# A change to a kernel

A Trainium2 kernel in Tile. Each change is traced through the code before it is run; then its result is given, and at the end why.

## The inputs

From the reference program:

~~~python
D_MODEL = 1024
BATCH = 1
SEQ = 256
DEPTH = 1
N_HEADS = 8
HEAD_DIM = D_MODEL // N_HEADS
ATTN_WIDTH = N_HEADS * HEAD_DIM
CONV_WIDTH = D_MODEL
CONV_KERNEL = 31
MOBA_BLOCK = 256
MOBA_TOPK = 3
Q_CHUNK = 64
D_FF = -(-8 * D_MODEL // (3 * 256)) * 256
EPS = 1e-6
IN_SPLITS = (CONV_WIDTH, CONV_WIDTH, ATTN_WIDTH, ATTN_WIDTH, ATTN_WIDTH, D_MODEL, D_MODEL)
IN_WIDTH = sum(IN_SPLITS)
kernel_name = 'hybrid_conformer_conv_moba_swiglu'
_first_inputs = setup_inputs
_narrow_inputs = setup_inputs
_drawn_inputs = setup_inputs
def setup_inputs(seed: int = 0) -> dict:
    key = jax.random.key(seed)
    ks = jax.random.split(key, 20)
    f32 = jnp.float32
    def nrm(k, shape, fan_in):
        return jax.random.normal(k, shape, f32) * (fan_in ** -0.5)
    def gain(k, shape):
        return 1.0 + 0.01 * jax.random.normal(k, shape, f32)
    def bias(k, shape):
        return 0.01 * jax.random.normal(k, shape, f32)
    return {
        'x': jax.random.normal(ks[0], (BATCH, SEQ, D_MODEL), f32),
        'norm1_g': gain(ks[1], (DEPTH, D_MODEL)),
        'w_in': nrm(ks[2], (DEPTH, D_MODEL, IN_WIDTH), D_MODEL),
        'dw_w': nrm(ks[3], (DEPTH, CONV_KERNEL, CONV_WIDTH), CONV_KERNEL),
        'dw_b': bias(ks[4], (DEPTH, CONV_WIDTH)),
        'conv_ln_g': gain(ks[5], (DEPTH, CONV_WIDTH)),
        'conv_ln_b': bias(ks[6], (DEPTH, CONV_WIDTH)),
        'w_conv_out': nrm(ks[7], (DEPTH, CONV_WIDTH, D_MODEL), CONV_WIDTH),
        'q_norm_g': gain(ks[8], (DEPTH, HEAD_DIM)),
        'k_norm_g': gain(ks[9], (DEPTH, HEAD_DIM)),
        'w_attn_out': nrm(ks[10], (DEPTH, ATTN_WIDTH, D_MODEL), ATTN_WIDTH),
        'w_out': nrm(ks[11], (DEPTH, D_MODEL, D_MODEL), D_MODEL),
        'norm2_g': gain(ks[12], (DEPTH, D_MODEL)),
        'w_ffn_gate': nrm(ks[13], (DEPTH, D_MODEL, D_FF), D_MODEL),
        'w_ffn_up': nrm(ks[14], (DEPTH, D_MODEL, D_FF), D_MODEL),
        'w_ffn_down': nrm(ks[15], (DEPTH, D_FF, D_MODEL), D_FF),
    }
def setup_inputs(seed=0):
    import zlib
    import numpy as np
    out = dict(_first_inputs(seed))
    spreads = {}
    factors = {'norm1_g': 8.0,
     'dw_b': 7.615,
     'conv_ln_g': 8.0,
     'conv_ln_b': 8.0,
     'q_norm_g': 8.0,
     'k_norm_g': 8.0,
     'norm2_g': 8.0}
    for name, (base, spread) in spreads.items():
        noise = np.random.default_rng([zlib.crc32(name.encode()), seed]).standard_normal(out[name].shape)
        drawn = base * np.exp(spread * noise) if base else spread * noise
        out[name] = __import__('jax').numpy.asarray(drawn.astype(out[name].dtype))
    for name, factor in factors.items():
        out[name] = (out[name] * factor).astype(out[name].dtype)
    return out
def setup_inputs(seed=0):
    out = dict(_narrow_inputs(seed))
    wider = {'dw_b': 4.81, 'conv_ln_g': 7.59, 'conv_ln_b': 7.52, 'norm2_g': 4.64}
    for name, times in wider.items():
        mean = out[name].mean()
        out[name] = (mean + times * (out[name] - mean)).astype(out[name].dtype)
    return out
def setup_inputs(seed=0):
    import zlib
    import numpy as np
    out = dict(_drawn_inputs(seed))
    spreads = {}
    factors = {}
    for name, (base, spread) in spreads.items():
        noise = np.random.default_rng([zlib.crc32(name.encode()), seed]).standard_normal(out[name].shape)
        drawn = base * np.exp(spread * noise) if base else spread * noise
        out[name] = __import__('jax').numpy.asarray(drawn.astype(out[name].dtype))
    for name, factor in factors.items():
        out[name] = (out[name] * factor).astype(out[name].dtype)
    return out
~~~

## The kernel

This version passes the check below. Lines that stand in the diff are not repeated here, as marked.

~~~python
# ... lines 1 to 3 stand in the diff
from concourse import mybir
from concourse.masks import make_identity
# ... lines 6 to 11 stand in the diff
P = 128
D = 1024
S = 256
T = S // P
H = 8
KC = 31
FF = 2816
KD = D // P
KF = FF // P
CW = 512
G = 2
EPS = 1e-6
BIG = 1e30
N_DW = KD * KC
C_G1, C_DB, C_LG, C_LB, C_G2 = (N_DW + KD * i for i in range(5))
# ... lines 27 to 36 stand in the diff
    cst = ctx.enter_context(tc.tile_pool(name="cst", bufs=1))
    wp = ctx.enter_context(tc.tile_pool(name="wp", bufs=1))
    t8 = ctx.enter_context(tc.tile_pool(name="t8", bufs=2))
    sm = ctx.enter_context(tc.tile_pool(name="sm", bufs=2))
# ... lines 41 to 121 stand in the diff
                       allow_small_or_imprecise_dtypes=True)
# ... lines 123 to 348 stand in the diff
    from concourse.bass_utils import run_bass_kernel_spmd
    def cols(w):
        k, n = w.shape
        return w.reshape(k // (G * P), G, P, n // CW, CW).transpose(3, 0, 2, 1, 4)
    def vec(v):
        return v.reshape(-1, P).T
    i = {name: np.asarray(a) for name, a in inputs.items()}
    x = i["x"].reshape(S, D)
    gate, up = i["w_ffn_gate"][0], i["w_ffn_up"][0]
    gu = np.stack([gate.reshape(D, FF // 256, 256), up.reshape(D, FF // 256, 256)], axis=2).reshape(D, 2 * FF)
# ... lines 359 to 369 stand in the diff
        "w_gu": cols(gu),
        "w_dn": cols(i["w_ffn_down"][0]),
    }
    nc = bacc.Bacc("TRN2", target_bir_lowering=False, num_devices=1)
    feed, args = {}, []
    for name, a in arrays.items():
        a = np.ascontiguousarray(a)
        feed[f"in_{name}"] = a
        args.append(nc.dram_tensor(f"in_{name}", a.shape, mybir.dt.from_np(a.dtype), kind="ExternalInput").ap())
    o = nc.dram_tensor("out_0", (S, D), F32, kind="ExternalOutput").ap()
    with tile.TileContext(nc) as tc:
        hybrid_block(tc, *args, o)
    r = run_bass_kernel_spmd(nc, [feed], core_ids=[0])
    return r.results[0]["out_0"].reshape(1, S, D)
~~~

## The check

Each version is built for the chip and then run in the instruction-level simulator with its race detector on. The run must end, and the outputs must be finite and agree with the reference within bounds. A version can fail by a data race, a semaphore race, a deadlock, NaN or inf, wrong values, a read of memory that it has not written, or a refusal by the build. The simulator fills memory that was never written with NaN and refuses most reads of bytes that still belong to an earlier tile. Tile gives a tile its slot at its first write; tiles of one tag take their slots in the order in which the code first writes them, while other ready work may be reordered; a deadlock over slots is found when the kernel is built.

## Change 1, to the kernel above

~~~diff
--- before.py
+++ after.py
@@ -1,3 +1,4 @@
+from collections import defaultdict
 from contextlib import ExitStack
 import concourse.bass as bass
 import concourse.tile as tile
@@ -6,6 +7,7 @@
 from concourse._compat import with_exitstack
 F32 = mybir.dt.float32
 F32R = mybir.dt.float32r
+BF16 = mybir.dt.bfloat16
 AF = mybir.ActivationFunctionType
 ALU = mybir.AluOpType
 PSUM = bass.MemoryType.PSUM
@@ -27,10 +29,16 @@
 C_QG = N_DW + 5 * KD
 C_KG = C_QG + 1
 N_PAR = C_KG + 1
-RAW_BUFS = 6
-SPL_BUFS = 7
-DMA_AHEAD = 12
-SPLIT_AHEAD = 6
+RAW_BUFS = 5
+SPL_BUFS = 8
+AHEAD = 6
+TAPS = 5
+HEAD_STEP = 3
+WARM = 8
+class Chunk:
+    def __init__(self, name, w, lhs, nk, done):
+        self.name, self.w, self.lhs, self.nk, self.done = name, w, lhs, nk, done
+        self.acc = None
 @with_exitstack
 def hybrid_block(ctx: ExitStack, tc: tile.TileContext, x, xT, par, w_in, w_co, w_ao, w_o, w_gu, w_dn, out):
     nc = tc.nc
@@ -41,81 +49,63 @@
     ps = ctx.enter_context(tc.tile_pool(name="ps", bufs=1, space=PSUM))
     early = ctx.enter_context(ExitStack())
     ea = early.enter_context(tc.tile_pool(name="ea", bufs=1))
-    pieces = []
-    for w, order, nk in (
-        (w_in, (2, 0, 3, 1, 4, 6, 8, 5, 7, 9, 10, 11, 12, 13), KD),
-        (w_ao, (0, 1), KD),
-        (w_co, (0, 1), KD),
-        (w_o, (0, 1), KD),
-        (w_gu, range(FF // 256), KD),
-        (w_dn, (0, 1), KF),
-    ):
-        for c in order:
-            pieces += [w[c, g] for g in range(nk // G)]
+    ctx.enter_context(tc.manual_schedule())
+    def bank(name, *shape):
+        return ps.tile([P, *shape], F32, tag="tr", bufs=4, name=name)
+    slots = []
+    jobs, late = defaultdict(list), defaultdict(list)
+    def add(*chunks):
+        n = chunks[0].nk // G
+        parts = [range(n)] if len(chunks) == 1 else [range(n // 2), range(n // 2, n)]
+        for part in parts:
+            for c in chunks:
+                slots.extend((c, g) for g in part)
     raw, hi, lo = {}, {}, {}
-    at = {"dma": 0, "split": 0, "use": 0}
+    at = {"dma": 0, "split": 0}
     def stream_dma(upto):
-        while at["dma"] < min(upto, len(pieces)):
+        while at["dma"] < min(upto, len(slots)):
             i = at["dma"]
+            c, g = slots[i]
             raw[i] = wp.tile([P, G, CW], F32, tag="raw", bufs=RAW_BUFS, name=f"raw{i}")
-            nc.sync.dma_start(raw[i], pieces[i])
+            nc.sync.dma_start(raw[i], c.w[g])
             at["dma"] += 1
     def stream_split(upto):
-        while at["split"] < min(upto, len(pieces)):
+        while at["split"] < min(upto, len(slots)):
             i = at["split"]
-            stream_dma(i + 1)
             hi[i] = wp.tile([P, G, CW], F32R, tag="whi", bufs=SPL_BUFS, name=f"whi{i}")
             lo[i] = wp.tile([P, G, CW], F32R, tag="wlo", bufs=SPL_BUFS, name=f"wlo{i}")
             r = raw.pop(i)
             nc.scalar.copy(hi[i], r)
             nc.vector.tensor_sub(lo[i], r, hi[i].bitcast(F32))
             at["split"] += 1
-    side = []
-    def drain(n):
-        for _ in range(min(n, len(side))):
-            side.pop(0)()
-    def chunk(lhs, nk, per_piece=0, t_outer=False):
-        xh, xl = lhs
-        acc = [ps.tile([P, CW], F32, tag="mm", bufs=4, name=f"mm{at['use']}_{t}") for t in range(T)]
-        n = nk // G
-        first = at["use"]
-        mine = []
-        for g in range(n):
-            i = first + g
-            stream_dma(i + DMA_AHEAD)
-            stream_split(i + SPLIT_AHEAD)
-            if not t_outer:
-                for j in range(G):
-                    k = g * G + j
-                    for t in range(T):
-                        mm(acc[t], xh, xl, i, j, k, t, nk)
-                hi.pop(i), lo.pop(i)
-            drain(per_piece)
-        at["use"] += n
-        return acc
-    def mm(a, xh, xl, i, j, k, t, nk):
-        tok = slice(t * P, (t + 1) * P)
-        nc.tensor.matmul(a, xh[:, k, tok], hi[i][:, j, :], start=(k == 0), stop=False)
-        nc.tensor.matmul(a, xh[:, k, tok], lo[i][:, j, :], start=False, stop=False)
-        nc.tensor.matmul(a, xl[:, k, tok], hi[i][:, j, :], start=False, stop=(k == nk - 1))
     def pair(name):
         return (
             t8.tile([P, KD, S], F32R, tag="t8h", name=name + "h"),
             t8.tile([P, KD, S], F32R, tag="t8l", name=name + "l"),
         )
+    def mm3(c, i, g, t):
+        xh, xl = c.lhs()
+        tok = slice(t * P, (t + 1) * P)
+        for j in range(G):
+            k = g * G + j
+            nc.tensor.matmul(c.acc[t], xh[:, k, tok], hi[i][:, j, :], start=(k == 0), stop=False)
+            nc.tensor.matmul(c.acc[t], xh[:, k, tok], lo[i][:, j, :], start=False, stop=False)
+            nc.tensor.matmul(c.acc[t], xl[:, k, tok], hi[i][:, j, :], start=False, stop=(k == c.nk - 1))
     prm = cst.tile([P, N_PAR], F32, name="prm")
     nc.scalar.dma_start(prm, par)
     xt = ea.tile([P, KD, S], F32, tag="vs", name="xt")
-    nc.sync.dma_start(xt[:, 0:2, :], xT[:, 0:2, :])
-    stream_dma(1)
-    nc.sync.dma_start(xt[:, 2:8, :], xT[:, 2:8, :])
-    stream_dma(5)
     xs = cst.tile([P, T, D], F32, name="xs")
-    nc.scalar.dma_start(xs, x.rearrange("(t p) d -> p t d", p=P))
+    warm = cst.tile([P, CW], BF16, name="warm")
+    nc.vector.memset(warm, 0.0)
+    wps = bank("wps", CW)
+    for _ in range(WARM):
+        nc.tensor.matmul(wps, warm[:, :P], warm, start=True, stop=True)
     ident = cst.tile([P, P], F32, name="ident")
     make_identity(nc, ident)
     mhalf = cst.tile([P, 8], F32, name="mhalf")
     nc.gpsimd.memset(mhalf, -0.5)
+    aT = ea.tile([P, KD, KC - 1 + S], F32, tag="aT", name="aT")
+    nc.gpsimd.memset(aT[:, :, : KC - 1], 0.0)
     dist = cst.tile([P, 3, P], F32, name="dist")
     for b, base in ((0, 0), (1, -P), (2, 0)):
         nc.gpsimd.iota(dist[:, b, :], pattern=[[1, P]], base=base, channel_multiplier=-1,
@@ -123,226 +113,373 @@
     for b in (0, 2):
         nc.gpsimd.affine_select(out=dist[:, b, :], in_=dist[:, b, :], compare_op=ALU.is_ge, fill=-BIG,
                                 base=0, pattern=[[-1, P]], channel_multiplier=1)
-    aT = ea.tile([P, KD, KC - 1 + S], F32, tag="aT", name="aT")
-    nc.gpsimd.memset(aT[:, :, : KC - 1], 0.0)
-    gqs = cst.tile([P, 1], F32, name="gqs")
-    nc.vector.tensor_scalar_mul(gqs, prm[:, C_QG : C_QG + 1], float(P) ** -0.5)
     def rsqrt_mean(o, ss, n, width):
         nc.vector.tensor_scalar(o, ss, 1.0 / n, EPS, op0=ALU.mult, op1=ALU.add)
         nc.gpsimd.tensor_tensor(o, o, mhalf[:, :width], op=ALU.pow)
-    xg = pair("xg")
-    for k in range(KD):
-        g = prm[:, C_G1 + k : C_G1 + k + 1]
-        nc.scalar.activation(xg[0][:, k, :], xt[:, k, :], AF.Copy, scale=g)
-        nc.vector.scalar_tensor_tensor(xg[1][:, k, :], xt[:, k, :], g, xg[0][:, k, :].bitcast(F32),
-                                       op0=ALU.mult, op1=ALU.subtract)
-        if k == 1:
-            stream_split(2)
-    junk = wp.tile([P, D], F32, tag="junk", name="junk")
-    ss = sm.tile([P, T], F32, name="ss")
-    for t in range(T):
-        nc.scalar.activation(junk, xs[:, t, :], AF.Square, accum_out=ss[:, t : t + 1])
+    xg, aoT, yT, mT, hT = {}, {}, {}, {}, {}
     rstd = cst.tile([P, T], F32, name="rstd")
-    rsqrt_mean(rstd, ss, D, T)
+    rhalf = cst.tile([P, T], F32, name="rhalf")
+    rstd2 = cst.tile([P, T], F32, name="rstd2")
+    gqs = cst.tile([P, 1], F32, name="gqs")
     def r1(t):
         return rstd[:, t : t + 1]
-    cacc = ea.tile([P, KD, S], F32, tag="cacc", name="cacc")
+    cacc = {}
+    yt = {}
+    bst = sm.tile([P, T, 4, 6], F32, bufs=1, name="bst")
+    mv = sm.tile([P, T, 2], F32, bufs=1, name="mv")
+    lr = sm.tile([P, T], F32, bufs=1, name="lr")
+    taps = []
     def conv_tap(j, k):
         w = prm[:, j * KC + k : j * KC + k + 1]
         src = aT[:, j, k : k + S]
+        if j not in cacc:
+            both = ea.tile([P, 2, S], F32, tag="cacc", bufs=2, name=f"cacc{j}")
+            cacc[j], cacc[j + 1] = both[:, 0, :], both[:, 1, :]
         if k == 0:
-            nc.vector.tensor_scalar(cacc[:, j, :], src, w, prm[:, C_DB + j : C_DB + j + 1],
+            nc.vector.tensor_scalar(cacc[j], src, w, prm[:, C_DB + j : C_DB + j + 1],
                                     op0=ALU.mult, op1=ALU.add)
         else:
-            nc.vector.scalar_tensor_tensor(cacc[:, j, :], src, w, cacc[:, j, :], op0=ALU.mult, op1=ALU.add)
-    def conv_block(b, gate, up):
+            nc.vector.scalar_tensor_tensor(cacc[j], src, w, cacc[j], op0=ALU.mult, op1=ALU.add)
+    def run_taps(slot, n):
+        for _ in range(min(n, len(taps))):
+            p, k, j = taps.pop(0)
+            conv_tap(2 * p + j, k)
+            if k == KC - 1 and j == 1:
+                jobs[slot + 1].append(lambda p=p: norm_stats(p))
+                if p == KD // 2 - 1:
+                    late[slot + 1].append(norm_scale)
+                    jobs[slot + 2].append(lambda: norm_back(0))
+                    jobs[slot + 3].append(lambda: norm_back(1))
+    def conv_done(p):
+        def done(slot, acc):
+            a = {}
+            def gate():
+                for t in range(T):
+                    sg = sm.tile([P, 256], F32, tag="e0", name=f"csg{p}{t}")
+                    nc.scalar.activation(sg, acc[t][:, :256], AF.Sigmoid, scale=r1(t))
+                    a[t] = sm.tile([P, 256], F32, tag="e1", name=f"ca{p}{t}")
+                    nc.vector.scalar_tensor_tensor(a[t], acc[t][:, 256:], r1(t), sg, op0=ALU.mult, op1=ALU.mult)
+            def turn():
+                tr = bank(f"atr{p}", 2, S)
+                for j in range(2):
+                    for t in range(T):
+                        nc.tensor.transpose(tr[:, j, t * P : (t + 1) * P], a[t][:, j * P : (j + 1) * P], ident)
+                nc.scalar.copy(aT[:, 2 * p : 2 * p + 2, KC - 1 :], tr)
+                taps.extend((p, k, j) for k in range(KC) for j in range(2))
+            jobs[slot + 1].append(gate)
+            jobs[slot + 2].append(turn)
+        return done
+    def norm_stats(p):
+        if not yt:
+            yt[0] = ea.tile([P, T, D], F32, tag="yt", name="yt")
+        tr = bank(f"ytr{p}", T, 256)
         for t in range(T):
-            sg = sm.tile([P, CW], F32, tag="e0", name=f"csg{b}{t}")
-            nc.scalar.activation(sg, gate[t], AF.Sigmoid, scale=r1(t))
-            a = sm.tile([P, CW], F32, tag="e1", name=f"ca{b}{t}")
-            nc.vector.scalar_tensor_tensor(a, up[t], r1(t), sg, op0=ALU.mult, op1=ALU.mult)
-            tr = ps.tile([P, 4, P], F32, tag="tr", bufs=2, name=f"atr{b}{t}")
-            for j in range(4):
-                nc.tensor.transpose(tr[:, j, :], a[:, j * P : (j + 1) * P], ident)
-            o = KC - 1 + t * P
-            nc.scalar.copy(aT[:, 4 * b : 4 * b + 4, o : o + P], tr)
-        for j0 in (0, 2):
-            for k in range(KC):
-                for j in (j0, j0 + 1):
-                    side.append(lambda j=4 * b + j, k=k: conv_tap(j, k))
+            for j in range(2):
+                nc.tensor.transpose(tr[:, t, j * P : (j + 1) * P], cacc[2 * p + j][:, t * P : (t + 1) * P], ident)
+        nc.scalar.copy(yt[0][:, :, p * 256 : (p + 1) * 256], tr)
+        for t in range(T):
+            nc.vector.bn_stats(bst[:, t, p, :], tr[:, t, :])
+    def norm_scale():
+        for t in range(T):
+            nc.vector.bn_aggr(mv[:, t, :], bst[:, t])
+        nc.vector.tensor_scalar_add(lr, mv[:, :, 1], EPS)
+        nc.gpsimd.tensor_tensor(lr, lr, mhalf[:, :T], op=ALU.pow)
+        for t in range(T):
+            nc.vector.tensor_scalar(yt[0][:, t, :], yt[0][:, t, :], mv[:, t, 0:1], lr[:, t : t + 1],
+                                    op0=ALU.subtract, op1=ALU.mult)
+    def norm_back(half):
+        if not yT:
+            yT[0] = pair("y")
+        yh, yl = yT[0]
+        for k2 in (4 * half, 4 * half + 2):
+            tr = bank(f"yb{k2}", 2, S)
+            sl = sm.tile([P, 2, S], F32, tag="u", name=f"sl{k2}")
+            for j in range(2):
+                k = k2 + j
+                for t in range(T):
+                    nc.tensor.transpose(tr[:, j, t * P : (t + 1) * P], yt[0][:, t, k * P : (k + 1) * P], ident)
+                nc.scalar.activation(sl[:, j, :], tr[:, j, :], AF.Silu, bias=prm[:, C_LB + k : C_LB + k + 1],
+                                     scale=prm[:, C_LG + k : C_LG + k + 1])
+            nc.scalar.copy(yh[:, k2 : k2 + 2, :], sl)
+            nc.vector.tensor_sub(yl[:, k2 : k2 + 2, :], sl, yh[:, k2 : k2 + 2, :].bitcast(F32))
+    vs = {}
+    qk = {}
+    def normed(name, b):
+        def done(slot, acc):
+            st = {}
+            def squares():
+                sq = st["sq"] = sm.tile([P, T, 4], F32, tag="sq", name="sq")
+                for t in range(T):
+                    for h in range(4):
+                        junk = sm.tile([P, P], F32, tag="junk", name="junk")
+                        nc.scalar.activation(junk, acc[t][:, h * P : (h + 1) * P], AF.Square, scale=r1(t),
+                                             accum_out=sq[:, t, h : h + 1])
+            def root():
+                m = st["m"] = sm.tile([P, T, 4], F32, tag="m", name="m")
+                rsqrt_mean(m.rearrange("p t h -> p (t h)"), st["sq"].rearrange("p t h -> p (t h)"), P, 8)
+                for t in range(T):
+                    nc.vector.tensor_scalar_mul(m[:, t, :], m[:, t, :], r1(t))
+            def scale():
+                o = qk[name, b] = ea.tile([P, T, CW], F32, tag=name, name=f"{name}{b}")
+                for h in range(4):
+                    for t in range(T):
+                        nc.scalar.activation(o[:, t, h * P : (h + 1) * P], acc[t][:, h * P : (h + 1) * P], AF.Copy,
+                                             scale=st["m"][:, t, h : h + 1])
+            jobs[slot + 1].append(squares)
+            late[slot + 1].append(root)
+            jobs[slot + 2].append(scale)
+        return done
+    def v_done(b):
+        def done(slot, acc):
+            def evac():
+                if not vs:
+                    vs[0] = ea.tile([P, T, D], F32, tag="vs", name="vs")
+                for t in range(T):
+                    nc.scalar.activation(vs[0][:, t, b * CW : (b + 1) * CW], acc[t], AF.Copy, scale=r1(t))
+            jobs[slot + 1].append(evac)
+            for i in range(4):
+                head(slot + 1 + i, slot + 2 + HEAD_STEP * i, 4 * b + i)
+        return done
+    def head(first, slot, h):
+        hs = slice((h % 4) * P, (h % 4 + 1) * P)
+        vh = slice(h * P, (h + 1) * P)
+        halves = ((0, slice(0, 1)), (1, slice(1, 3)))
+        s = {}
+        def turn():
+            tq = bank(f"tq{h}", 4, P)
+            for i, n in enumerate("qk"):
+                for t in range(T):
+                    nc.tensor.transpose(tq[:, 2 * i + t, :], qk[n, h // 4][:, t, hs], ident)
+            s["q"] = sm.tile([P, S], F32, tag="qT", bufs=4, name=f"qT{h}")
+            s["k"] = sm.tile([P, S], F32, tag="kT", bufs=4, name=f"kT{h}")
+            nc.scalar.activation(s["q"], tq[:, 0:2, :], AF.Copy, scale=gqs)
+            nc.scalar.activation(s["k"], tq[:, 2:4, :], AF.Copy, scale=prm[:, C_KG : C_KG + 1])
+        def score():
+            s["bias"] = sm.tile([P, 3, P], F32, tag="bias", name=f"bias{h}")
+            nc.scalar.mul(s["bias"], dist, 2.0 ** (-8.0 * (h + 1) / H))
+            s["sc"] = bank(f"sc{h}", 4, P)
+            nc.tensor.matmul(s["sc"][:, 0, :], s["q"][:, :P], s["k"][:, :P], start=True, stop=True)
+            nc.tensor.matmul(s["sc"][:, 1:3, :], s["q"][:, P:], s["k"], start=True, stop=True)
+        def soft():
+            sx = s["bias"]
+            p = s["p"] = sm.tile([P, 3, P], F32, tag="p", name=f"p{h}")
+            nmx = sm.tile([P, T], F32, tag="nmx", name=f"nmx{h}")
+            den = sm.tile([P, T], F32, tag="den", name=f"den{h}")
+            for t, b in halves:
+                nc.vector.tensor_tensor_reduce(sx[:, b, :], s["sc"][:, b, :], s["bias"][:, b, :], scale=-1.0,
+                                               scalar=3.0e38, op0=ALU.add, op1=ALU.min, accum_out=nmx[:, t : t + 1])
+            for t, b in halves:
+                nc.scalar.activation(p[:, b, :], sx[:, b, :], AF.Exp, bias=nmx[:, t : t + 1], scale=-1.0,
+                                     accum_out=den[:, t : t + 1])
+            s["den"] = den
+        def divide():
+            nc.vector.reciprocal(s["den"], s["den"])
+            for t, b in halves:
+                nc.scalar.activation(s["p"][:, b, :], s["p"][:, b, :], AF.Copy, scale=s["den"][:, t : t + 1])
+        def turn_p():
+            tp = bank(f"tp{h}", 4, P)
+            for i in range(3):
+                nc.tensor.transpose(tp[:, i, :], s["p"][:, i, :], ident)
+            s["pT"] = sm.tile([P, 3, P], F32, tag="pT", name=f"pT{h}")
+            nc.scalar.copy(s["pT"], tp[:, 0:3, :])
+        def values():
+            if not aoT:
+                aoT[0] = pair("ao")
+            pv = bank(f"pv{h}", S)
+            nc.tensor.matmul(pv, vs[0][:, 0, vh], s["pT"][:, 0:2, :], start=True, stop=False)
+            nc.tensor.matmul(pv[:, P:], vs[0][:, 1, vh], s["pT"][:, 2, :], start=False, stop=True)
+            nc.scalar.copy(aoT[0][0][:, h, :], pv)
+            s["pv"] = pv
+        def rest():
+            nc.vector.tensor_sub(aoT[0][1][:, h, :], s["pv"], aoT[0][0][:, h, :].bitcast(F32))
+        jobs[first].append(turn)
+        jobs[slot].append(score)
+        late[slot].append(soft)
+        late[slot + 1].append(divide)
+        jobs[slot + 2].append(turn_p)
+        jobs[slot + 3].append(values)
+        late[slot + 3].append(rest)
+    sgs = ea.tile([P, 2, T, D], F32, tag="sgs", name="sgs")
+    mg = sgs[:, 1]
+    def gate_done(i, b):
+        def done(slot, acc):
+            def evac():
+                for t in range(T):
+                    nc.scalar.activation(sgs[:, i, t, b * CW : (b + 1) * CW], acc[t], AF.Tanh,
+                                         scale=rhalf[:, t : t + 1])
+            jobs[slot + 1].append(evac)
+        return done
+    def attn_done(b):
+        cols = slice(b * CW, (b + 1) * CW)
+        def done(slot, acc):
+            def evac():
+                for t in range(T):
+                    nc.vector.scalar_tensor_tensor(mg[:, t, cols], mg[:, t, cols], 1.0, acc[t],
+                                                   op0=ALU.add, op1=ALU.mult)
+            late[slot + 1].append(evac)
+        return done
+    def merge_done(b):
+        cols = slice(b * CW, (b + 1) * CW)
+        def done(slot, acc):
+            def evac():
+                for t in range(T):
+                    u = sm.tile([P, CW], F32, tag="u", name=f"u{b}{t}")
+                    nc.vector.scalar_tensor_tensor(u, sgs[:, 0, t, cols], 1.0, acc[t], op0=ALU.add, op1=ALU.mult)
+                    nc.vector.tensor_add(mg[:, t, cols], mg[:, t, cols], u)
+            def turn():
+                if not mT:
+                    mT[0] = pair("m")
+                mh, ml = mT[0]
+                for k2 in (4 * b, 4 * b + 2):
+                    tr = bank(f"mtr{k2}", 2, S)
+                    for j in range(2):
+                        for t in range(T):
+                            nc.tensor.transpose(tr[:, j, t * P : (t + 1) * P],
+                                                mg[:, t, (k2 + j) * P : (k2 + j + 1) * P], ident)
+                    nc.scalar.activation(mh[:, k2 : k2 + 2, :], tr, AF.Copy, scale=0.5)
+                    nc.vector.scalar_tensor_tensor(ml[:, k2 : k2 + 2, :], tr, 0.5, mh[:, k2 : k2 + 2, :].bitcast(F32),
+                                                   op0=ALU.mult, op1=ALU.subtract)
+            jobs[slot + 1].append(evac)
+            jobs[slot + 3].append(turn)
+        return done
+    s2 = sm.tile([P, T, 2], F32, bufs=1, name="s2")
+    def out_done(b):
+        cols = slice(b * CW, (b + 1) * CW)
+        def done(slot, acc):
+            def evac():
+                for t in range(T):
+                    nc.vector.tensor_add(xs[:, t, cols], xs[:, t, cols], acc[t])
+            def turn():
+                if not hT:
+                    hT[0] = pair("h")
+                hh, hl = hT[0]
+                for k2 in (4 * b, 4 * b + 2):
+                    tr = bank(f"htr{k2}", 2, S)
+                    for j in range(2):
+                        k = k2 + j
+                        g = prm[:, C_G2 + k : C_G2 + k + 1]
+                        for t in range(T):
+                            nc.tensor.transpose(tr[:, j, t * P : (t + 1) * P], xs[:, t, k * P : (k + 1) * P], ident)
+                        nc.scalar.activation(hh[:, k, :], tr[:, j, :], AF.Copy, scale=g)
+                        nc.vector.scalar_tensor_tensor(hl[:, k, :], tr[:, j, :], g, hh[:, k, :].bitcast(F32),
+                                                       op0=ALU.mult, op1=ALU.subtract)
+            def squares():
+                for t in range(T):
+                    junk = sm.tile([P, CW], F32, tag="u", name="junk2")
+                    nc.scalar.activation(junk, xs[:, t, cols], AF.Square, accum_out=s2[:, t, b : b + 1])
+                if b:
+                    nc.vector.tensor_add(rstd2, s2[:, :, 0], s2[:, :, 1])
+                    rsqrt_mean(rstd2, rstd2, D, T)
+            jobs[slot + 1].append(evac)
+            jobs[slot + 2].append(turn)
+            late[slot + 2].append(squares)
+        return done
+    ff = {}
+    def ffn_done(c):
+        def done(slot, acc):
+            f = {}
+            def gate():
+                for t in range(T):
+                    r = rstd2[:, t : t + 1]
+                    sg = sm.tile([P, 256], F32, tag="e0", name=f"fs{c}{t}")
+                    nc.scalar.activation(sg, acc[t][:, :256], AF.Silu, scale=r)
+                    f[t] = sm.tile([P, 256], F32, tag="e1", name=f"f{c}{t}")
+                    nc.vector.scalar_tensor_tensor(f[t], acc[t][:, 256:], r, sg, op0=ALU.mult, op1=ALU.mult)
+            def turn():
+                if not ff:
+                    early.close()
+                    late_pool = ctx.enter_context(tc.tile_pool(name="ff", bufs=1))
+                    ff[0] = (late_pool.tile([P, KF, S], F32R, name="fh"), late_pool.tile([P, KF, S], F32R, name="fl"))
+                fh, fl = ff[0]
+                k2 = slice(2 * c, 2 * c + 2)
+                tr = bank(f"ftr{c}", 2, S)
+                for j in range(2):
+                    for t in range(T):
+                        nc.tensor.transpose(tr[:, j, t * P : (t + 1) * P], f[t][:, j * P : (j + 1) * P], ident)
+                nc.scalar.copy(fh[:, k2, :], tr)
+                nc.vector.tensor_sub(fl[:, k2, :], tr, fh[:, k2, :].bitcast(F32))
+            jobs[slot + 1].append(gate)
+            jobs[slot + 2].append(turn)
+        return done
+    def store(b, t, acc, parts):
+        w = CW // parts
+        for i in range(parts):
+            cols = slice(b * CW + i * w, b * CW + (i + 1) * w)
+            o = sm.tile([P, w], F32, tag="u", name=f"o{b}{t}{i}")
+            nc.vector.tensor_add(o, acc[t][:, i * w : (i + 1) * w], xs[:, t, cols])
+            nc.sync.dma_start(out[t * P : (t + 1) * P, cols], o)
+    def down_done(b):
+        def done(slot, acc):
+            if b == 0:
+                late[slot + 1].append(lambda: [store(b, t, acc, 1) for t in range(T)])
+        return done
+    for p in range(KD // 2):
+        add(Chunk(f"conv{p}", w_in[p], lambda: xg[0], KD, conv_done(p)))
     for b in range(2):
-        gate = chunk(xg, KD, 4 if b else 0)
-        up = chunk(xg, KD, 4 if b else 0)
-        conv_block(b, gate, up)
-    vs = ea.tile([P, T, D], F32, tag="vs", name="vs")
-    aoT = pair("ao")
-    def normed(pt, name):
-        o = ea.tile([P, T, CW], F32, tag=name, name=name)
-        sq = sm.tile([P, T, 4], F32, tag="sq", name="sq")
-        for t in range(T):
-            for h in range(4):
-                nc.scalar.activation(junk[:, :P], pt[t][:, h * P : (h + 1) * P], AF.Square, scale=r1(t),
-                                     accum_out=sq[:, t, h : h + 1])
-        m = sm.tile([P, T, 4], F32, tag="m", name="m")
-        rsqrt_mean(m.rearrange("p t h -> p (t h)"), sq.rearrange("p t h -> p (t h)"), P, 8)
-        for t in range(T):
-            nc.vector.tensor_scalar_mul(m[:, t, :], m[:, t, :], r1(t))
-            nc.vector.tensor_tensor(o[:, t, :].rearrange("p (h d) -> p h d", h=4),
-                                    pt[t].rearrange("p (h d) -> p h d", h=4),
-                                    m[:, t, :, None].to_broadcast([P, 4, P]), op=ALU.mult)
-        return o
-    def head(h, qn, kn):
-        hs = slice((h % 4) * P, (h % 4 + 1) * P)
-        bias = sm.tile([P, 3, P], F32, tag="bias", name=f"bias{h}")
-        nc.scalar.mul(bias, dist, 2.0 ** (-8.0 * (h + 1) / H))
-        tq = ps.tile([P, 4, P], F32, tag="tr", bufs=2, name=f"tq{h}")
-        for i, src in enumerate((qn, kn)):
-            for t in range(T):
-                nc.tensor.transpose(tq[:, 2 * i + t, :], src[:, t, hs], ident)
-        qT = sm.tile([P, S], F32, tag="qT", name=f"qT{h}")
-        kT = sm.tile([P, S], F32, tag="kT", name=f"kT{h}")
-        nc.scalar.activation(qT, tq[:, 0:2, :], AF.Copy, scale=gqs)
-        nc.scalar.activation(kT, tq[:, 2:4, :], AF.Copy, scale=prm[:, C_KG : C_KG + 1])
-        sc = ps.tile([P, 4, P], F32, tag="at", bufs=2, name=f"sc{h}")
-        nc.tensor.matmul(sc[:, 0, :], qT[:, :P], kT[:, :P], start=True, stop=True)
-        nc.tensor.matmul(sc[:, 1:3, :], qT[:, P:], kT, start=True, stop=True)
-        s = sm.tile([P, 3, P], F32, tag="s", name=f"s{h}")
-        p = sm.tile([P, 3, P], F32, tag="p", name=f"p{h}")
-        nmx = sm.tile([P, T], F32, tag="nmx", name=f"nmx{h}")
-        den = sm.tile([P, T], F32, tag="den", name=f"den{h}")
-        for t, b in ((0, slice(0, 1)), (1, slice(1, 3))):
-            nc.vector.tensor_tensor_reduce(s[:, b, :], sc[:, b, :], bias[:, b, :], scale=-1.0, scalar=3.0e38,
-                                           op0=ALU.add, op1=ALU.min, accum_out=nmx[:, t : t + 1])
-            nc.scalar.activation(p[:, b, :], s[:, b, :], AF.Exp, bias=nmx[:, t : t + 1], scale=-1.0,
-                                 accum_out=den[:, t : t + 1])
-        nc.vector.reciprocal(den, den)
-        for t, b in ((0, slice(0, 1)), (1, slice(1, 3))):
-            nc.vector.tensor_scalar_mul(p[:, b, :], p[:, b, :], den[:, t : t + 1])
-        tp = ps.tile([P, 4, P], F32, tag="tr", bufs=2, name=f"tp{h}")
-        for i in range(3):
-            nc.tensor.transpose(tp[:, i, :], p[:, i, :], ident)
-        pT = sm.tile([P, 3, P], F32, tag="pT", name=f"pT{h}")
-        nc.scalar.copy(pT, tp[:, 0:3, :])
-        pv = ps.tile([P, S], F32, tag="at", bufs=2, name=f"pv{h}")
-        vh = slice(h * P, (h + 1) * P)
-        nc.tensor.matmul(pv, vs[:, 0, vh], pT[:, 0:2, :], start=True, stop=False)
-        nc.tensor.matmul(pv[:, P:], vs[:, 1, vh], pT[:, 2, :], start=False, stop=True)
-        nc.scalar.copy(aoT[0][:, h, :], pv)
-        nc.vector.tensor_sub(aoT[1][:, h, :], pv, aoT[0][:, h, :].bitcast(F32))
-    for b in range(2):
-        qn = normed(chunk(xg, KD, 5), "qn")
-        kn = normed(chunk(xg, KD, 5), "kn")
-        v = chunk(xg, KD, 5)
-        for t in range(T):
-            nc.scalar.activation(vs[:, t, b * CW : (b + 1) * CW], v[t], AF.Copy, scale=r1(t))
-        for h in range(4 * b, 4 * b + 4):
-            head(h, qn, kn)
-    sgs = ea.tile([P, 2, T, D], F32, tag="sgs", name="sgs")
+        add(Chunk(f"q{b}", w_in[4 + b], lambda: xg[0], KD, normed("q", b)))
+        add(Chunk(f"k{b}", w_in[6 + b], lambda: xg[0], KD, normed("k", b)))
+        add(Chunk(f"v{b}", w_in[8 + b], lambda: xg[0], KD, v_done(b)))
     for i in range(2):
         for b in range(2):
-            a = chunk(xg, KD, 5)
+            add(Chunk(f"g{i}{b}", w_in[10 + 2 * i + b], lambda: xg[0], KD, gate_done(i, b)))
+    for b in range(2):
+        add(Chunk(f"ao{b}", w_ao[b], lambda: aoT[0], KD, attn_done(b)))
+    add(*(Chunk(f"co{b}", w_co[b], lambda: yT[0], KD, merge_done(b)) for b in range(2)))
+    add(*(Chunk(f"wo{b}", w_o[b], lambda: mT[0], KD, out_done(b)) for b in range(2)))
+    ffn = [Chunk(f"gu{c}", w_gu[c], lambda: hT[0], KD, ffn_done(c)) for c in range(FF // 256)]
+    add(*ffn[:2])
+    for c in ffn[2:]:
+        add(c)
+    for b in range(2):
+        add(Chunk(f"dn{b}", w_dn[b], lambda: ff[0], KF, down_done(b)))
+    xg[0] = pair("xg")
+    for q in range(4):
+        nc.sync.dma_start(xt[:, 2 * q : 2 * q + 2, :], xT[:, 2 * q : 2 * q + 2, :])
+        stream_dma(q + 1)
+    nc.sync.dma_start(xs, x.rearrange("(t p) d -> p t d", p=P))
+    stream_dma(AHEAD)
+    for q in range(4):
+        for k in (2 * q, 2 * q + 1):
+            g = prm[:, C_G1 + k : C_G1 + k + 1]
+            nc.scalar.activation(xg[0][0][:, k, :], xt[:, k, :], AF.Copy, scale=g)
+            nc.vector.scalar_tensor_tensor(xg[0][1][:, k, :], xt[:, k, :], g, xg[0][0][:, k, :].bitcast(F32),
+                                           op0=ALU.mult, op1=ALU.subtract)
+        stream_split(q + 1)
+    def first_norm():
+        ss = sm.tile([P, T, 2], F32, bufs=1, name="ss")
+        for t in range(T):
+            for b in range(2):
+                junk = sm.tile([P, CW], F32, tag="u", name="junk1")
+                nc.scalar.activation(junk, xs[:, t, b * CW : (b + 1) * CW], AF.Square, accum_out=ss[:, t, b : b + 1])
+        nc.vector.tensor_add(rstd, ss[:, :, 0], ss[:, :, 1])
+        rsqrt_mean(rstd, rstd, D, T)
+        nc.vector.tensor_scalar_mul(rhalf, rstd, 0.5)
+        nc.vector.tensor_scalar_mul(gqs, prm[:, C_QG : C_QG + 1], float(P) ** -0.5)
+    late[1].append(first_norm)
+    n = len(slots)
+    tail = 3
+    for slot, (c, g) in enumerate(slots):
+        for job in jobs.pop(slot, ()):
+            job()
+        if g == 0:
+            c.acc = [ps.tile([P, CW], F32, tag="mm", bufs=4, name=f"{c.name}_{t}") for t in range(T)]
+        if slot < n - tail:
             for t in range(T):
-                nc.scalar.activation(sgs[:, i, t, b * CW : (b + 1) * CW], a[t], AF.Sigmoid, scale=r1(t))
-    mg = sgs[:, 1]
-    for b in range(2):
-        a = chunk(aoT, KD, 5)
-        cols = slice(b * CW, (b + 1) * CW)
-        for t in range(T):
-            nc.vector.tensor_mul(mg[:, t, cols], a[t], mg[:, t, cols])
-    drain(len(side))
-    yt = ea.tile([P, T, D], F32, tag="vs", name="yt")
-    mv = sm.tile([P, T, 2], F32, name="mv")
-    lr = sm.tile([P, T], F32, name="lr")
-    for t in range(T):
-        st = sm.tile([P, 2, 6], F32, tag="st", name=f"st{t}")
-        for b in range(2):
-            tr = ps.tile([P, 4, P], F32, tag="tr", bufs=2, name=f"ytr{b}{t}")
-            for j in range(4):
-                nc.tensor.transpose(tr[:, j, :], cacc[:, 4 * b + j, t * P : (t + 1) * P], ident)
-            cols = slice(b * CW, (b + 1) * CW)
-            nc.scalar.copy(yt[:, t, cols], tr.rearrange("p j c -> p (j c)"))
-            nc.vector.bn_stats(st[:, b, :], tr.rearrange("p j c -> p (j c)"))
-        nc.vector.bn_aggr(mv[:, t, :], st)
-        rsqrt_mean(lr[:, t : t + 1], mv[:, t, 1:2], 1, 1)
-        nc.vector.tensor_scalar(yt[:, t, :], yt[:, t, :], mv[:, t, 0:1], lr[:, t : t + 1],
-                                op0=ALU.subtract, op1=ALU.mult)
-    yT = pair("y")
-    for k2 in range(0, KD, 2):
-        tr = ps.tile([P, 2, S], F32, tag="tr", bufs=2, name=f"yb{k2}")
-        sl = sm.tile([P, 2, S], F32, tag="e0", name=f"sl{k2}")
-        for j in range(2):
-            k = k2 + j
+                mm3(c, slot, g, t)
+        elif slot == n - 1:
             for t in range(T):
-                nc.tensor.transpose(tr[:, j, t * P : (t + 1) * P], yt[:, t, k * P : (k + 1) * P], ident)
-            nc.scalar.activation(sl[:, j, :], tr[:, j, :], AF.Silu, bias=prm[:, C_LB + k : C_LB + k + 1],
-                                 scale=prm[:, C_LG + k : C_LG + k + 1])
-        nc.vector.tensor_copy(yT[0][:, k2 : k2 + 2, :], sl)
-        nc.vector.tensor_sub(yT[1][:, k2 : k2 + 2, :], sl, yT[0][:, k2 : k2 + 2, :].bitcast(F32))
-    mT = None
-    for b in range(2):
-        a = chunk(yT, KD)
-        if mT is None:
-            mT = pair("m")
-        cols = slice(b * CW, (b + 1) * CW)
-        for t in range(T):
-            u = sm.tile([P, CW], F32, tag="e1", name=f"u{b}{t}")
-            nc.vector.tensor_mul(u, a[t], sgs[:, 0, t, cols])
-            nc.vector.tensor_add(mg[:, t, cols], mg[:, t, cols], u)
-        for k2 in range(4 * b, 4 * b + 4, 2):
-            tr = ps.tile([P, 2, S], F32, tag="tr", bufs=2, name=f"mtr{k2}")
-            for j in range(2):
-                for t in range(T):
-                    nc.tensor.transpose(tr[:, j, t * P : (t + 1) * P], mg[:, t, (k2 + j) * P : (k2 + j + 1) * P],
-                                        ident)
-            nc.scalar.copy(mT[0][:, k2 : k2 + 2, :], tr)
-            nc.vector.tensor_sub(mT[1][:, k2 : k2 + 2, :], tr, mT[0][:, k2 : k2 + 2, :].bitcast(F32))
-    hT = None
-    s2 = sm.tile([P, T, 2], F32, name="s2")
-    for b in range(2):
-        a = chunk(mT, KD)
-        if hT is None:
-            hT = pair("h")
-        cols = slice(b * CW, (b + 1) * CW)
-        for t in range(T):
-            nc.vector.tensor_add(xs[:, t, cols], xs[:, t, cols], a[t])
-        for k in range(4 * b, 4 * b + 4):
-            g = prm[:, C_G2 + k : C_G2 + k + 1]
-            tr = ps.tile([P, 2, P], F32, tag="tr", bufs=2, name=f"htr{k}")
-            for t in range(T):
-                nc.tensor.transpose(tr[:, t, :], xs[:, t, k * P : (k + 1) * P], ident)
-            trf = tr.rearrange("p t c -> p (t c)")
-            nc.scalar.activation(hT[0][:, k, :], trf, AF.Copy, scale=g)
-            nc.vector.scalar_tensor_tensor(hT[1][:, k, :], trf, g, hT[0][:, k, :].bitcast(F32),
-                                           op0=ALU.mult, op1=ALU.subtract)
-        for t in range(T):
-            nc.scalar.activation(junk[:, :CW], xs[:, t, cols], AF.Square, accum_out=s2[:, t, b : b + 1])
-    rstd2 = cst.tile([P, T], F32, name="rstd2")
-    nc.vector.tensor_add(rstd2, s2[:, :, 0], s2[:, :, 1])
-    rsqrt_mean(rstd2, rstd2, D, T)
-    early.close()
-    late = ctx.enter_context(tc.tile_pool(name="late", bufs=1))
-    fh = late.tile([P, KF, S], F32R, name="fh")
-    fl = late.tile([P, KF, S], F32R, name="fl")
-    for c in range(FF // 256):
-        a = chunk(hT, KD)
-        tr = ps.tile([P, 2, S], F32, tag="tr", bufs=2, name=f"ftr{c}")
-        for t in range(T):
-            r = rstd2[:, t : t + 1]
-            sg = sm.tile([P, 256], F32, tag="e0", name=f"fs{c}{t}")
-            nc.scalar.activation(sg, a[t][:, :256], AF.Silu, scale=r)
-            f = sm.tile([P, 256], F32, tag="e1", name=f"f{c}{t}")
-            nc.vector.scalar_tensor_tensor(f, a[t][:, 256:], r, sg, op0=ALU.mult, op1=ALU.mult)
-            for j in range(2):
-                nc.tensor.transpose(tr[:, j, t * P : (t + 1) * P], f[:, j * P : (j + 1) * P], ident)
-        nc.scalar.copy(fh[:, 2 * c : 2 * c + 2, :], tr)
-        nc.vector.tensor_sub(fl[:, 2 * c : 2 * c + 2, :], tr, fh[:, 2 * c : 2 * c + 2, :].bitcast(F32))
-    for b in range(2):
-        a = chunk((fh, fl), KF)
-        cols = slice(b * CW, (b + 1) * CW)
-        for t in range(T):
-            o = sm.tile([P, CW], F32, tag="e1", name=f"o{b}{t}")
-            nc.vector.tensor_add(o, a[t], xs[:, t, cols])
-            nc.sync.dma_start(out[t * P : (t + 1) * P, cols], o)
+                for i in range(tail):
+                    mm3(c, n - tail + i, g - tail + 1 + i, t)
+                store(1, t, c.acc, 2)
+        stream_dma(slot + AHEAD + RAW_BUFS)
+        stream_split(slot + AHEAD)
+        run_taps(slot, TAPS - 3)
+        for job in late.pop(slot, ()):
+            job()
+        run_taps(slot, 3)
+        if g == c.nk // G - 1:
+            c.done(slot, c.acc)
+    assert not taps and not jobs and not late
 def kernel(**inputs):
     import numpy as np
     import concourse.bacc as bacc
@@ -359,11 +496,15 @@
     dw = i["dw_w"][0].reshape(KC, KD, P).transpose(2, 1, 0).reshape(P, N_DW)
     par = np.concatenate([dw] + [vec(i[n][0]) for n in (
         "norm1_g", "dw_b", "conv_ln_g", "conv_ln_b", "norm2_g", "q_norm_g", "k_norm_g")], axis=1)
+    w_in = i["w_in"][0]
+    cu, cg = (w_in[:, j * D : (j + 1) * D].reshape(D, KD // 2, 256) for j in range(2))
+    conv = np.stack([cg, cu], axis=2).reshape(D, 2 * D)
+    w_in = np.concatenate([conv, w_in[:, 2 * D :]], axis=1)
     arrays = {
         "x": x,
         "xT": x.T.reshape(KD, P, S).transpose(1, 0, 2),
         "par": par,
-        "w_in": cols(i["w_in"][0]),
+        "w_in": cols(w_in),
         "w_co": cols(i["w_conv_out"][0]),
         "w_ao": cols(i["w_attn_out"][0]),
         "w_o": cols(i["w_out"][0]),
~~~

### Trace

1. Hunks in diff order.
   - Imports, `BF16`, and constants: raw 6→5, split 7→8, `AHEAD`, `TAPS`, `HEAD_STEP`, `WARM`, class `Chunk`.
   - Streams: `tc.manual_schedule()`, PSUM tags `tr` (4) and `mm` (4), `slots`, `jobs`, `late`.
   - Prologue: warm-up matmuls, `aT` memset, loads on sync.
   - Convolution in four 256-wide chunks, with `cacc` pairs and an own `yt`.
   - Attention cut into jobs by slot, Tanh gates, merge, out, ffn, store.
   - Driver loop, and the host's regrouping of `w_in`.

2. Slot count. The conv chunks take 0–15. q0, k0, v0 take 16–27, and q1, k1, v1 take 28–39. Gates take 40–55, ao 56–63, co 64–71, wo 72–79, gu 80–123, dn0 124–134, dn1 135–145, so n = 146. A slot runs jobs, matmuls, stream, two taps, late, three taps, then `done`. Every `done` appends to a later slot, so no appended job misses its pop.

3. Is the host layout right? `cg` is columns 1024–2047 and `cu` is 0–1023. The old order used chunk 2 (from column 1024) as the Sigmoid gate and chunk 0 as up. The new chunk has gate in `[:256]` and up in `[256:]`, as `conv_done` reads it. q 4+b, k 6+b, v 8+b and gates 10+2i+b match the old list.

4. Weight stream. Prologue `stream_dma(AHEAD)` issues raw 0..5 over five buffers, before any split. So raw5 waits for the split of raw0, emitted later. At slot s, `stream_dma(s + 11)` ends at raw s+10, whose buffer is that of raw s+5, split by the next call. Can this lock? The DMAs are on sync and the readers on ScalarE and VectorE. Split s+5 needs only raw s+5, earlier on sync, and the release of whi s-3, whose matmuls are already written. Sync waits alone, and no wait points back. The old code also issued raw i+11 before the split of i+5 on six buffers. What `manual_schedule` does to slot assignment is not printed; this stays a residue.

5. Split tail. Slots 143 and 144 run no matmul; slot 145 runs 143, 144, 145 with g = 8, 9, 10. Does a split need them early? Split 145 is emitted at slot 140 and reuses 137, already consumed. `store(1, t, c.acc, 2)` follows the last matmul of its t.

6. `mm` banks: each chunk takes two, so chunk c reuses those of c-2. v0 at 24 reuses q0's, last read by `scale` at 21. co0 at 64 reuses ao0's, read in late[60]. co1 at 66 reuses ao1's, read in late[64]. wo0 at 72 reuses co0's, read at 70; wo1 at 74 reuses co1's, read at 72. gu0 at 80 has wo0's, read at 78, and gu1 at 82 has wo1's, read at 80. gu2 at 88 has gu0's, read at 86. dn1 at 135 has gu10's, read at 124. With four `tr` banks this makes eight. Paired groups sit in separate banks, so one `start` cannot clear another's written bits, which the Trainium skill's PSUM page places per bank and quadrant.

7. `tr` banks. Only `sc` and `pv` outlive their job, to the same slot's late list. Crowded slots: 41 has pv3, tq5 and sc4; 32 has pv0 and sc1; 43 has tq7, tp4 and `norm_stats(2)`. No fifth tile is first written before the oldest one's reader. In `turn` of `out_done`, ScalarE reads half j=0 and then PE writes j=1 of that bank; Tile orders same-bank accesses of two engines within a tensor.

8. Taps: turns at 5, 9, 13, 17 add 62 each, 248 in all. Five per slot end p0 at 17, p1 at 29, p2 at 42, p3 at 54. `norm_stats(3)` runs at 55, `norm_scale` in late[55], and `norm_back` at 56 and 57. co0 reads yT from 64. `cacc` pair 2 starts at slot 29, after `norm_stats(0)` at 18. Each channel's first tap k=0 writes it whole, and `bst` column p is filled by `norm_stats(p)`.

9. `t8` has two buffers in order xg, ao, y, m, h. ao is first written at 32. y at 56 replaces xg, whose last matmul is slot 55. m at 72 replaces ao, last read at 63. h at 79 replaces y, last read at 71. For operands: wo0 at 72 and 73 reads mT k 0–3, written in jobs[72] first; k 4–7 come at 74 for slot 76. hT k 4–7 come at 81 for slot 84. All precede.

10. Heads. Turns run at 28–31 and scores at 29, 32, 35, 38; the second half turns at 40–43 and scores at 41–50. q1's `scale` at 33 overwrites the bufs=1 tile after turn 31; k1's is at 37. qT and kT have four buffers. h7 ends at 53, before ao0 at 56. `vs` replaces `xt` at 28, well after the prologue. `sx = s["bias"]` is an exact elementwise in-place write.

11. Values. sigmoid(z) = (1 + tanh(z/2))/2; `rhalf` supplies the half, `+1` is in both products, and 0.5 in both `mh` and `ml`. `rstd` comes from late[1], first used at 4. `rstd2` comes from late[81], used at 86. `gqs` is written in late[1]. New Vector operations each take at most one PSUM tensor, and GpSimd touches SBUF only.

12. Space per partition, rounding small tiles to 32 bytes.
    - cst: 1184+8192+1024+512+32+1536+128 = 12608.
    - wp: 21×4096 = 86016.
    - t8: 32768.
    - sm: 320 + 18688 + 8192 = 27200.
    - ea: 8192+9152+4096+8192+8192+16384 = 54208.

    The total is 212800, against 208 KiB = 212992, which the Trainium skill's SBUF page gives only as approximate. It fits by 192 bytes; a further builder reserve is not visible. Not closed fully.

13. `early.close()` runs at the first ffn turn, slot 87. The last read of ea is `mg` at slot 74. ff needs 45056 bytes, under 54208. All of fh is written by slot 125; dn0 reads k 20–21 at 134.

14. End: late[135] is the last queued job, so the assertion holds. `wps` is written and never read.

15. No definite fault stands. The riskiest new access is y over xg at slot 56, closed by the gates' last matmul at slot 55. What remains is the 192-byte margin and the unseen handling of raw5 ahead of split 0. The forecast is a pass, with a build refusal next, then a slot deadlock.

Verdict before the run: it passes the check (chance of passing: 82 in 100).

### Result

The version passed the check.

## Why change 1 passed

A near version deadlocked:

~~~text
DeadlockException: Deadlock detected!
Tile raw43_1189 (needed by I-1190, InstDMACopy from kernel.py::70) is waiting for a slot of tag 'raw' of pool 'wp' (bufs=5); all of that tag's slots are held by raw38_985, raw39_1011, raw40_1050, raw41_1093, raw42_1144.
Tile q1_1168 (needed by I-1169, InstActivation from kernel.py::226) is waiting for a slot of tag 'q' of pool 'ea' (bufs=1); all of that tag's slots are held by q0_754.
If the tiles on a line above must be live at the same time, raise bufs= for their tag or give some of them another tag.
  line 521, in kernel: with tile.TileContext(nc) as tc:
~~~

From that version to this one (the hunks that bear on the fault; one other is left out):

~~~diff
--- before.py
+++ after.py
@@ -239,7 +239,7 @@
             jobs[slot + 1].append(evac)
             for i in range(4):
-                head(slot + 1 + HEAD_STEP * i, 4 * b + i)
-        return done
-    def head(slot, h):
+                head(slot + 1 + i, slot + 2 + HEAD_STEP * i, 4 * b + i)
+        return done
+    def head(first, slot, h):
         hs = slice((h % 4) * P, (h % 4 + 1) * P)
         vh = slice(h * P, (h + 1) * P)
@@ -251,11 +251,11 @@
                 for t in range(T):
                     nc.tensor.transpose(tq[:, 2 * i + t, :], qk[n, h // 4][:, t, hs], ident)
-            s["q"] = sm.tile([P, S], F32, tag="qT", name=f"qT{h}")
-            s["k"] = sm.tile([P, S], F32, tag="kT", name=f"kT{h}")
+            s["q"] = sm.tile([P, S], F32, tag="qT", bufs=4, name=f"qT{h}")
+            s["k"] = sm.tile([P, S], F32, tag="kT", bufs=4, name=f"kT{h}")
             nc.scalar.activation(s["q"], tq[:, 0:2, :], AF.Copy, scale=gqs)
             nc.scalar.activation(s["k"], tq[:, 2:4, :], AF.Copy, scale=prm[:, C_KG : C_KG + 1])
+        def score():
             s["bias"] = sm.tile([P, 3, P], F32, tag="bias", name=f"bias{h}")
             nc.scalar.mul(s["bias"], dist, 2.0 ** (-8.0 * (h + 1) / H))
-        def score():
             s["sc"] = bank(f"sc{h}", 4, P)
             nc.tensor.matmul(s["sc"][:, 0, :], s["q"][:, :P], s["k"][:, :P], start=True, stop=True)
@@ -293,11 +293,11 @@
         def rest():
             nc.vector.tensor_sub(aoT[0][1][:, h, :], s["pv"], aoT[0][0][:, h, :].bitcast(F32))
-        jobs[slot].append(turn)
-        jobs[slot + 1].append(score)
-        late[slot + 1].append(soft)
-        late[slot + 2].append(divide)
-        jobs[slot + 3].append(turn_p)
-        jobs[slot + 4].append(values)
-        late[slot + 4].append(rest)
+        jobs[first].append(turn)
+        jobs[slot].append(score)
+        late[slot].append(soft)
+        late[slot + 1].append(divide)
+        jobs[slot + 2].append(turn_p)
+        jobs[slot + 3].append(values)
+        late[slot + 3].append(rest)
     sgs = ea.tile([P, 2, T, D], F32, tag="sgs", name="sgs")
     mg = sgs[:, 1]
~~~

The fragile place is the single `q` buffer. In `normed`, `ea.tile([P, T, CW], F32, tag=name, ...)` takes no `bufs`, and `ea` has `bufs=1`. q1 fills slots 28–31, so its `scale` runs at slot 33 and can have the buffer only once q0's last reader is behind it. Those readers are the `turn` jobs of heads 0–3.

Here `head(slot + 1 + i, ...)` puts them at 28, 29, 30, 31, and k1 follows only at 37. Since `turn` now runs up to seven slots ahead of `score`, `bufs=4` on `qT` and `kT` holds all four heads. With two, head 3 at 31 would wait for head 1's score at 32 (not run).

The near version used `HEAD_STEP * i` for `turn`: 28, 31, 34, 37. At 33, q1 needed a buffer that heads 2 and 3 had yet to read. The message says so: "q1_1168 ... is waiting for a slot of tag 'q'", held by `q0_754`. Likely ScalarE then stood at that activation, so the split of raw38, issued later in slot 33, never came; raw43, also issued there, waited for raw38's buffer. The deciding rule, a slot is freed only after its tile's last reader, fits the message; in-order ScalarE comes here from `tc.manual_schedule()`.

On a chip. No chip run of this version is shown, and a pass in the simulator leaves that open.

The trace in hindsight. Step 10 decided it: turns 28–31, q1's `scale` at 33, k1's at 37, four buffers for `qT` and `kT`; all recount. Step 15 calls "y over xg at slot 56" the riskiest; its order is true, but the near run points to the `q` buffer of step 10.

Steps 2, 6, 8 and 9 also recount: 146 slots, tap ends 17, 29, 42, 54. Step 12 recounts to 212800 bytes, 192 below 212992.

The build settles two open doubts: step 12's space, and step 4's raw5 issued ahead of split 0, which rested on unseen `manual_schedule` behaviour.

To carry over. When jobs are moved between slots by hand under `manual_schedule`, list for each single-buffer tag the slot of the next tile's first write and the slot of every reader of the old tile; no reader may wait, directly or through other engines, for work issued behind that write on the write's engine. When reads are moved earlier, recount the buffers of what they produce until it is consumed.
